# A change to a kernel

A Trainium2 kernel in raw Bass. Each change is traced through the code before it is run; then its result is given, and at the end why.

## The inputs

From the reference program:

~~~python
D_MODEL = 1024
BATCH = 1
SEQ = 512
DEPTH = 2
CHUNK = 64
Q_BLOCK = 128
EPS = 1e-6
MLA_HEADS = 6
MLA_Q_RANK = 256
MLA_KV_RANK = 128
MLA_NOPE = 64
MLA_ROPE = 32
MLA_V = 64
ROPE_THETA = 10000.0
DIFF_HEADS = 6
DIFF_QK = 32
DIFF_V = 2 * DIFF_QK
CH_HEADS = 4
CH_HD = 64
CH_LEFT = 8
CH_BAND = (CH_LEFT + 1) * CHUNK
REL_MAX = 256
N_REL = REL_MAX + CHUNK
MLA_WIDTH = MLA_HEADS * MLA_V
DIFF_WIDTH = DIFF_HEADS * DIFF_V
CH_WIDTH = CH_HEADS * CH_HD
MIX_WIDTH = MLA_WIDTH + DIFF_WIDTH + CH_WIDTH
IN_MLA = MLA_Q_RANK + MLA_KV_RANK + MLA_ROPE
IN_DIFF = 2 * DIFF_HEADS * 2 * DIFF_QK + DIFF_HEADS * DIFF_V
IN_CH = 3 * CH_WIDTH
IN_WIDTH = IN_MLA + IN_DIFF + IN_CH
D_FF = 2816
CONV_W = 3
DEPTH_2 = 1
N_HEADS_ATTN = 8
HEAD_DIM = 64
D_ATTN = N_HEADS_ATTN * HEAD_DIM
D_SSM = D_MODEL // 2
SSM_GROUP = 16
N_SSM_GROUPS = D_SSM // SSM_GROUP
SSM_STATE = 64
DT_MIN = 1e-3
DT_MAX = 1e-1
N_EXPERT_GROUPS = 4
EXPERTS_PER_GROUP = 8
TOP_K = 2
D_EXPERT = D_MODEL // 4
def setup_inputs(seed=0):
    out = dict(first_inputs(seed))
    for name, value in second_inputs(seed + 1).items():
        if name != "x":
            out[name + "_2"] = value
    return out
def setup_inputs(seed=0):
    import zlib
    import numpy as np
    out = dict(_drawn_inputs(seed))
    spreads = {}
    factors = {'mla_q_norm': 3.001,
     'mla_kv_norm': 2.957,
     'diff_norm': 3.172,
     'mla_out_norm': 2.887,
     'chunk_out_norm': 4.49,
     'norm_mix_g_2': 2.827,
     'q_norm_g_2': 7.855,
     'k_norm_g_2': 5.667,
     'ssm_A_re_2': 64.0,
     'ssm_B_im_2': 2.765,
     'ssm_C_re_2': 2.673,
     'b_router_group_2': 29.057,
     'b_router_expert_2': 8.0,
     'ssm_C_im_2': 2.835,
     'norm_ffn_g_2': 3.905}
    for name, (base, spread) in spreads.items():
        noise = np.random.default_rng([zlib.crc32(name.encode()), seed]).standard_normal(out[name].shape)
        drawn = base * np.exp(spread * noise) if base else spread * noise
        out[name] = __import__('jax').numpy.asarray(drawn.astype(out[name].dtype))
    for name, factor in factors.items():
        out[name] = (out[name] * factor).astype(out[name].dtype)
    return out
~~~

## The kernel

This version passes the check below. Parts that the changes do not touch are left out, as marked.

~~~python
import math
from contextlib import ExitStack
import concourse.bass as bass
from concourse import mybir
F32 = mybir.dt.float32
F32R = mybir.dt.float32r
I32 = mybir.dt.int32
ALU = mybir.AluOpType
ACT = mybir.ActivationFunctionType
AX_X = mybir.AxisListType.X
P = 128
T = 512
D = 1024
KD = D // P
NQ = T // P
# ... lines 16 to 21 left out
JF = D_FF // P
MLA_SCALE = (NOPE + ROPE) ** -0.5
DIFF_SCALE = DIFF_QK ** -0.5
CH_SCALE = CH_HD ** -0.5
MASKED = -1e30
VCOLS = DIFF_H * DIFF_V + CH_H * CH_HD
SLOT = 2 * KD * P
RING = 3
FEATURE_BLOCKS = 7
TOKEN_BLOCKS = 3
BLOCKS_PROJ = FEATURE_BLOCKS + TOKEN_BLOCKS
BLOCKS_MLA = 2
BLOCKS_OUT = 4
BLOCKS_FFN_IN = JF
BLOCKS_FFN_OUT = 2 * KD
BLOCK_MLA = BLOCKS_PROJ
BLOCK_OUT = BLOCK_MLA + BLOCKS_MLA
BLOCK_FFN_IN = BLOCK_OUT + BLOCKS_OUT
BLOCK_FFN_OUT = BLOCK_FFN_IN + BLOCKS_FFN_IN
LAYER_BLOCKS = BLOCK_FFN_OUT + BLOCKS_FFN_OUT
assert LAYER_BLOCKS % RING == 0
BODY = 2 * RING
OUT_BUFFER = [n % 3 if n < BLOCKS_FFN_OUT - 2 else n % 2 for n in range(BLOCKS_FFN_OUT)]
ACTS_FIRST = 19
SPLIT_FFN = BLOCKS_PROJ + BLOCKS_OUT
SPLIT_OUT = SPLIT_FFN + JF
SPLITS = SPLIT_OUT + BLOCKS_FFN_OUT
# ... lines 49 to 62 left out
CON = {}
# ... lines 64 to 73 left out
TILE_OF_PAIR = (3, 4, 5, 6, 7, 0, 1, 2)
FIRST_CHUNK = DIFF_H * NQ
FIRST_MLA = FIRST_CHUNK + CH_H * NQ
PBLOCKS = []
# ... lines 78 to 83 left out
HEADS = MLA_H + DIFF_H + CH_H
NMAPS = len(MAPS)
NPB = len(PBLOCKS)
assert NPB == HEADS * NQ
PAIR = 2 * NQ
PAIRS = HEADS // 2
# ... lines 90 to 96 left out
VALUE_LAG = LAG + 2
LAG2 = 3
VALUE_LAG2 = LAG2 + 2
SMALL = [(name, h) for h in range(MLA_H) for name in ("uq", "uk")] + [("uv", tc) for tc in range(NQ)]
# ... lines 101 to 106 stand in the diff
    for t in range(NPB + VALUE_LAG + NQ):
        ahead = t | 1 if t < FIRST_MLA else t
        while scored < NMAPS and (t >= NPB or scored <= max(PBLOCKS[min(ahead, NPB - 1)][3])):
            order.append(("scores", scored))
            scored += 1
        pair, kc = divmod(t - VALUE_LAG - PAIR + 1, PAIR)
        if 0 <= pair < PAIRS and kc < NQ:
            order.append(("heads", pair, kc))
        if LAG <= t < NPB + LAG:
# ... lines 116 to 128 stand in the diff
    out += [("ffn_half", 0), ("ffn_half", 1), ("ffn_out", 0), ("ffn_out", 1)]
    out += [(name, m) for m in range(2, KD) for name in ("ffn_half", "ffn_out")]
# ... lines 131 to 133 left out
PLACE = {name: n + 1 for n, name in enumerate(LAYER_OUT)}
# ... lines 135 to 142 left out
def done(l, *name):
    return l * PER_LAYER + (PER_LAYER + PLACE[name])
# ... lines 145 to 167 left out
SSM = D // 2
SG, SC, SN = 32, 16, 64
ST = SG * SN // P
SPC = 2 * SC
# ... lines 172 to 221 left out
def attention2_order():
    order = []
# ... lines 224 to 284 left out
OUT_NORM_TILES = [(3, 4), (4, 5), (5, 6), (6, 8), (0, 3)]
PLAIN = 2
SPLIT_ORDER = tuple(range(PLAIN, KD)) + tuple(range(PLAIN))
TILE_ORDER = (SPLIT_ORDER, TILE_OF_PAIR, SPLIT_ORDER)
assert TILE_OF_PAIR == tuple(k for lo, hi in OUT_NORM_TILES for k in range(lo, hi))
def build(nc, a, out):
    with ExitStack() as ctx:
        def sb(name, shape, dt=F32):
            return ctx.enter_context(nc.sbuf_tensor(name, shape, dt))
        def sem(name):
            return ctx.enter_context(nc.semaphore(name))
        def second_names(*parts):
            with ExitStack() as place:
                return [place.enter_context(nc.sbuf_tensor(name, shape, dt)) for name, shape, dt in parts]
        x = sb("x", [P, KD, T])
        w_low, ring = [None] * RING, [None] * RING
# ... lines 301 to 310 left out
        gdiff = sb("gdiff", [P, 3])
# ... lines 312 to 316 left out
        (h_low,) = second_names(("h_low", [P, KD, T], F32R))
        h = sb("h", [P, KD, T])
        (w_low[0],) = second_names(("w_low0", [P, SLOT], F32R))
        ring[0] = sb("ring0", [P, SLOT])
        (experts,) = second_names(("experts", [P, EXPERT_SLOTS * EXPERT_WORDS], F32))
        w_high = second_names(("before_w_high", [P, 6 * T], F32), *[(f"w_high{n}", [P, SLOT], F32R) for n in range(2)])[1:]
        spare_high, _, tmp_high = second_names(("spare_high", [P, CH_H, T], F32R), ("between_highs", [P, 10 * T], F32),
                                             ("tmp_high", [P, 2, T], F32R))
        w2_first = second_names(*[(f"w2_first{n}", [P, SLOT], F32R) for n in range(2)])
# ... lines 326 to 328 left out
        trig = extra[:, 4 * T:5 * T]
        pos_i = extra[:, 5 * T:6 * T].bitcast(I32)
# ... lines 331 to 336 stand in the diff
        act_low, _, act_high_first = second_names(
            ("act_low", [P, JF, T], F32R), ("between", [P, 6 * T], F32), ("act_high_first", [P, IN_WORK, T], F32R))
        tail = second_names(("before_tail", [P, 44 * T - 2 * NQ * P - 256], F32), ("tail", [P, 2 * NQ * P + 256], F32))[1]
        work = sb("work", [P, 22 * 1024])
        used = [0]
        def part(words):
            used[0] += words
            assert used[0] <= 22 * 1024
            return work[:, used[0] - words:used[0]]
# ... lines 346 to 352 left out
        pt = [x[:, NQ * n:NQ * (n + 1), :] for n in range(2)]
        pt += [part(NQ * T).rearrange("p (c t) -> p c t", c=NQ) for _ in range(2)]
# ... lines 355 to 365 stand in the diff
        s5r, s5cr, s5ci, s5nci, s5ang, s5sc, s5a, s5b, s5den, s5t = (
            s5[:, 0, :], s5[:, 1, :], s5[:, 2, :], s5[:, 3, :], s5[:, 4:6, :], s5[:, 6:8, :], s5[:, 8:10, :],
            s5[:, 10:12, :], s5[:, 12, :], s5[:, 13:15, :])
        vpow = sb("vpow", [P, 9, 2, ST])
        (wf_split,) = second_names(("wf_split", [P, 2, KD * FH], F32R))
        sb("wf_place", [P, 2, KD * FH])
        cmix_high = second_names(*[(f"cmix_high{n}", [P, T], F32R) for n in range(2)])
        cmix = [sb(f"cmix{n}", [P, ST * SPC]) for n in range(2)]
        (rt_high,) = second_names(("rt_high", [P, 2, T], F32R))
        rt = sb("rt", [P, 9, NQ, NE])
# ... lines 376 to 381 stand in the diff
        joint_gains = s5[:, 18, 0:KD]
        eps_squared = s5[:, 19, 0:1]
        late_square = work[:, 28 * T - 5 * T // 2:28 * T - T // 2]
        assert (EARLY_EXPERTS * EXPERT_WORDS + KD * 2 * DE) - (4 + 1 + 1 + EXTRA_PROBS) * T - P * NQ * (NQ + 1) // 2 == 28 * T - 5 * T // 2
        def square_tiles(i, part=0):
            if i == FFN2:
# ... lines 388 to 393 stand in the diff
        ka = part(FH * T).rearrange("p (h t) -> p h t", h=FH)
        va = part(NQ * FH * FD).rearrange("p (c v) -> p c v", c=NQ)
# ... lines 396 to 453 left out
        bank = [ctx.enter_context(nc.psum_tensor(f"bank{b}", [P, T], F32)) for b in range(8)]
        def c(name, n=None):
            lo, hi = CON[name]
            return con[:, lo:hi] if n is None else con[:, lo + n:lo + n + 1]
        def c2(name, n=None):
            lo, hi = CON2[name]
            return con2[:, lo:hi] if n is None else con2[:, lo + n:lo + n + 1]
        def g(name, n):
            lo = PAR[name][0]
            return par[:, lo + n:lo + n + 1]
        pe_done = sem("pe_done")
# ... lines 465 to 475 left out
        arrived = [sem(f"arrived{s}") for s in range(RING)]
# ... lines 477 to 479 left out
        squares = sem("squares")
# ... lines 481 to 488 left out
        token_out = sem("token_out")
# ... lines 490 to 500 left out
        second_scaled = sem("second_scaled")
        mixed_maps = sem("mixed_maps")
# ... lines 503 to 508 stand in the diff
        x_added = sem("x_added")
        h_rounded = sem("h_rounded")
        h_split = sem("h_split")
        w_rounded = sem("w_rounded")
        w_split = sem("w_split")
# ... lines 514 to 597 left out
        def _(sp):
# ... lines 599 to 610 left out
            for l in range(LAYERS):
# ... lines 612 to 638 left out
                with sp.Fori(1, JF // RING) as r:
                    for s in range(RING):
                        sp.wait_ge(pe_done, r * (2 * RING) + (done(l, "ffn_in", s, 1) - 2 * RING))
                        slot = (BLOCK_FFN_IN + s) % RING
# ... lines 643 to 734 left out
        def _(pe):
            order = []
            def finish(ins, *name):
                order.append(name)
                return ins.then_inc(pe_done, 1)
            def weights(l, n):
                pe.wait_ge(arrived[n % RING], l * (LAYER_BLOCKS // RING * 16) + 16 * (n // RING + 1))
                return ring[n % RING]
            def keep_busy(dst, count):
                for _ in range(count):
                    pe.matmul(dst[:], c("ones"), con[:, 0:T], start=True, stop=True)
            def norm_sum(i, dst, *name, part=0, idle=None):
# ... lines 747 to 752 left out
                finish(pe.matmul(dst[:], c("ones"), pair[(KD - 1) % 2], start=False, stop=True), *name)
            pe.sem_inc(pe_done, PER_LAYER)
            pe.wait_ge(con_in, 16)
            for l in range(LAYERS):
                if l:
                    norm_sum(l * 2, bank[7], "norm", 0, idle=bank[6])
                else:
                    for k in range(KD):
                        pe.wait_ge(squares, squares_at(0, k))
# ... lines 762 to 780 stand in the diff
                        pe.wait_ge(normed, l * (2 * KD) + (norm * KD + k + 1))
                        for s in range(2):
                            ins = pe.matmul(bank[s][:], w[:, (k * 2 + s) * P:(k * 2 + s + 1) * P], h[:, k, :], start=k == 0, stop=False)
                    finish(ins, "plain", norm)
                    pe.wait_ge(w_split, l * SPLITS + (n0 + 1))
                    for k in range(PLAIN, KD):
                        pe.wait_ge(h_split, l * (3 * KD) + (i * KD + k - PLAIN + 1))
                        for s in range(2):
                            ins = three(bank[s][:], w_high[0], w_low[n % RING], slice((k * 2 + s) * P, (k * 2 + s + 1) * P), k, k)
                            if k == KD - 1:
                                finish(ins, *names[s])
                def wait_plain(i, p):
                    if p >= KD - PLAIN:
                        pe.wait_ge(h_split, l * (3 * KD) + (i * KD + p + 1))
                first_two_plain(0, 0, 0, 0, [("feature", 0), ("feature", 1)])
                for n in range(1, FEATURE_BLOCKS):
                    pe.wait_ge(w_split, l * SPLITS + (n + 1))
# ... lines 798 to 813 left out
                def token_tile(b, tc):
# ... lines 815 to 818 left out
                    if tc == 0:
                        pe.wait_ge(w_split, l * SPLITS + (n + 1))
                    if t >= 2:
                        pe.wait_ge(token_out, l * (4 * NQ) + (t - 1))
# ... lines 823 to 829 left out
                def up_tile(name, n):
                    if name == "uq":
                        w = weights(l, BLOCK_MLA)
                        pe.wait_ge(token_out, l * (4 * NQ) + TOKEN_BLOCKS * NQ)
# ... lines 834 to 843 left out
                    else:
                        w = weights(l, BLOCK_MLA + 1)
                        pe.wait_ge(uq_out, l * (2 * MLA_H) + 2 * MLA_H)
                        pe.wait_ge(token_out, l * (4 * NQ) + TOKEN_BLOCKS * NQ + n)
# ... lines 848 to 850 left out
                for name in attention_order():
                    step, n = name[0], name[1]
                    if step == "scores":
# ... lines 854 to 866 left out
                        elif kind == "diff":
# ... lines 868 to 874 left out
                        finish(ins, "scores", n)
                    elif step == "token":
# ... lines 877 to 882 stand in the diff
                            pe.wait_ge(turned, l * NPB + (n - 1))
                        else:
# ... lines 885 to 887 left out
                        else:
                            pe.wait_ge(scaled, l * (NPB - DIFF_H * NQ) + (n - FIRST_CHUNK + 1))
# ... lines 890 to 893 left out
                    else:
                        kind, kc = PBLOCKS[PAIR * n][0], name[2]
                        o = bank[5]
                        if kc == 0:
                            pe.wait_ge(turned, l * NPB + PAIR * (n + 1))
                            pe.wait_ge(token_out, l * (4 * NQ) + (4 * NQ if kind == "mla" else TOKEN_BLOCKS * NQ))
                            if n:
                                pe.wait_ge(head_out, l * PAIRS + n)
                        v_all, first = (vm, DIFF_H + CH_H) if kind == "mla" else (vt, 0)
                        for s_ in range(2):
                            at = (2 * n + s_ - first) * MLA_V
# ... lines 905 to 918 stand in the diff
                        m = 2 * b + s
# ... lines 920 to 926 stand in the diff
                def ffn_in(slot, j, jj, used_up):
                    par_ = jj % 2
                    pe.wait_ge(w_split, j + (l * SPLITS + (SPLIT_FFN + 1)))
                    for s in range(2):
                        if used_up is not None:
                            pe.wait_ge(conv_done, used_up + s)
                        for p, k in enumerate(SPLIT_ORDER):
                            if isinstance(j, int) and j == 1 and s == 0:
                                wait_plain(2, p)
                            ins = three(bank[2 * par_ + s][:], w_high[par_], w_low[slot], slice((k * 2 + s) * P, (k * 2 + s + 1) * P), k, p)
# ... lines 937 to 950 left out
                def ffn_out(m, lo, hi):
                    n = 2 * m + lo // (JF // 2)
                    high, low = w_high[OUT_BUFFER[n]], w_low[(BLOCK_FFN_OUT + n) % RING]
                    dst = bank[4 + m % 2][:]
                    pe.wait_ge(w_split, l * SPLITS + (SPLIT_OUT + n + 1))
# ... lines 956 to 971 left out
                for m in range(2, KD):
                    pe.wait_ge(x_added, l * (2 * KD) + (KD + m - 1))
# ... lines 974 to 980 left out
            def weights2(n):
                pe.wait_ge(arrived[n % RING], RING0 + 16 * (n // RING + 1))
# ... lines 983 to 987 left out
            pe.wait_ge(w_split, U_SPLIT)
            for k in range(KD):
                pe.wait_ge(h_split, H2_SPLITS + k + 1)
# ... lines 991 to 994 left out
            def mid_tile(i):
                name, n = MID_TILES[i][0], B2_MID + i // 2
                high, low = mid_high[i // 2 % 2], w_low[n % RING]
                dst = bank[i % 2]
                if i % 2 == 0:
                    pe.wait_ge(w_split, MID_SPLIT + i // 2)
# ... lines 1001 to 1098 left out
            for name in attention2_order():
                step, n = name[0], name[1]
# ... lines 1101 to 1292 left out
        def _(pool):
# ... lines 1294 to 1317 left out
            def power_table(st):
                def step(ins):
# ... lines 1320 to 1425 left out
        def _(act):
            def root(i):
                act.activation(rstd[:, 0, :], bank[7][:], ACT.Ln, scale=1.0 / D, bias=c("eps")).then_inc(logs, 1)
                act.wait_ge(logs, i + 1)
                act.activation(rstd[:, 1, :], rstd[:, 0, :], ACT.Exp, scale=-0.5).then_inc(rstd_ready, 1)
# ... lines 1431 to 1438 left out
            for k in range(KD):
                act.wait_ge(x_in[k * X_PARTS // KD], 16)
                act.activation(h[:, k, :], x[:, k, :], ACT.Square).then_inc(squares, 1)
            for l in range(LAYERS):
                def round_weights(n, par_, words=SLOT, lo=0, at=l):
                    act.wait_ge(arrived[n % RING], at * (LAYER_BLOCKS // RING * 16) + 16 * (n // RING + 1))
                    act.activation(w_high[par_][:, lo:words], ring[n % RING][:, lo:words], ACT.Copy).then_inc(w_rounded, 1)
# ... lines 1446 to 1450 left out
                for k in TILE_ORDER[0]:
                    act.wait_ge(normed, l * (2 * KD) + (k + 1))
                    act.activation(h_high[:, k, :], h[:, k, :], ACT.Copy).then_inc(h_rounded, 1)
                act.wait_ge(lam_step, l * 5 + 2)
                act.activation(lam[:, 2:4], lam[:, 0:2], ACT.Exp).then_inc(lam_exp, 1)
                if l == 0:
                    act.wait_ge(con2_in, 16)
                    act.activation(s5[:, 15, :], c2("log_dt"), ACT.Exp).then_inc(s5_act, 1)
                for t in range(14):
                    if l == 0 and t == 3:
                        act.wait_ge(s5_step, 2)
                        act.activation(s5r, s5a[:, 0, :], ACT.Exp).then_inc(s5_act, 1)
# ... lines 1463 to 1468 left out
                    if t < 3:
                        act.activation(cqkv[:, t, :], bank[t % 4][:], ACT.Copy).then_inc(feature_out, 1)
                    elif t == 3:
                        act.wait_ge(roped, l * (MLA_H + 2) + 1)
                        act.activation(stat[:, 0, 0:1], c("eps"), ACT.Copy).then_inc(feature_out, 1)
                        act.wait_ge(feature_out, l * 14 + 3)
                        for k in range(3):
                            act.activation(sq3[:, k, :], cqkv[:, k, :], ACT.Square).then_inc(mla_squares, 1)
                    else:
                        scale = 1.0 if 7 <= t < 10 or t >= 12 else (c("diff_q", t - 4) if t < 7 else CH_SCALE)
                        dst = {4: 0, 5: 1, 6: 2, 7: 3, 8: 4, 9: 5, 10: 6, 11: 7, 12: 8, 13: 9}[t]
                        act.activation(qk[:, dst, :], bank[t % 4][:], ACT.Copy, scale=scale).then_inc(feature_out, 1)
                    if t % 2 and t < 13:
                        round_weights((t + 3) // 2, (t + 3) // 2 % 2)
                def mla_roots():
                    act.wait_ge(pe_done, done(l, "sum_q", 0))
                    act.activation(tmp[2][:], bank[4][:], ACT.Ln, scale=1.0 / Q_RANK, bias=c("eps")).then_inc(mla_logs, 1)
                    act.wait_ge(pe_done, done(l, "sum_kv", 0))
                    act.activation(tmp[3][:], bank[3][:], ACT.Ln, scale=1.0 / KV_RANK, bias=c("eps")).then_inc(mla_logs, 1)
                    act.wait_ge(mla_logs, l * 2 + 2)
                    act.activation(tmp[2][:], tmp[2][:], ACT.Exp, scale=-0.5).then_inc(mla_rstd, 1)
                    act.activation(tmp[3][:], tmp[3][:], ACT.Exp, scale=-0.5).then_inc(mla_rstd, 1)
                def up_copy(name, n):
                    act.wait_ge(pe_done, done(l, name, n))
                    if name == "uq":
                        act.activation(qm[0:NOPE, n, :], bank[6][0:NOPE, :], ACT.Copy, scale=MLA_SCALE).then_inc(uq_out, 1)
                    else:
                        act.activation(km[0:NOPE, n, :], bank[6][0:NOPE, :], ACT.Copy).then_inc(uq_out, 1)
                def turn(t):
                    kind, hd, i, maps = PBLOCKS[t]
                    act.wait_ge(pe_done, done(l, "turn", t))
                    pair = t // PAIR
                    if t == 0 and l:
                        act.wait_ge(x_parked, 16 * l)
                    if t == PAIR:
                        act.wait_ge(pe_done, done(l, "token", TOKEN_BLOCKS - 1, NQ - 1))
                    if t % PAIR == 0 and pair >= 2:
                        act.wait_ge(pe_done, done(l, "heads", pair - 2, NQ - 1))
# ... lines 1507 to 1512 stand in the diff
                    t = PBLOCK_OF[u]
                    if u == PBLOCKS[t][3][0] and BETWEEN.get(t - 1, ("",))[0] in ("uq", "uk"):
                        up_copy(*BETWEEN[t - 1])
                    act.wait_ge(maxed, l * NMAPS + (u + 1))
                    act.activation(probs[u % PBUF][:, 0:nk], probs[u % PBUF][:, 0:nk], ACT.Exp, bias=stat[:, 0, u:u + 1],
                                   scale=-1.0, accum_out=rsum[:, u:u + 1]).then_inc(exped, 1)
                    if u < PBLOCKS[t][3][-1]:
                        continue
                    if t == 0:
                        round_weights(FEATURE_BLOCKS + 1, (FEATURE_BLOCKS + 1) % 2)
                    elif t == 2:
                        mla_roots()
# ... lines 1525 to 1530 stand in the diff
                        turn(copied)
# ... lines 1532 to 1555 stand in the diff
                        round_weights(BLOCK_OUT + m // 2 + 2, m // 2 % 2, lo=PLAIN * 2 * P if m == 5 else 0)
                    act.wait_ge(x_added, l * (2 * KD) + (m + 1))
                    square(l * 2 + 1, m)
                round_weights(BLOCK_FFN_IN + 1, 1)
                act.wait_ge(pe_done, done(l, "norm", 1))
                root(l * 2 + 1)
                def conv_tap(j, par_, ready, free):
                    for s in range(2):
# ... lines 1564 to 1566 left out
                        act.activation(conv[2 * par_ + s], bank[2 * par_ + s][:], ACT.Identity,
                                       scale=conv_g(2, s, j), bias=conv_g(3, s, j)).then_inc(conv_base, 1)
# ... lines 1569 to 1576 left out
                for p, k in enumerate(TILE_ORDER[2]):
                    act.wait_ge(normed, l * (2 * KD) + (KD + k + 1))
                    act.activation(h_high[:, k, :], h[:, k, :], ACT.Copy).then_inc(h_rounded, 1)
                words = block_words(BLOCK_FFN_OUT)
                def round_acts(lo, hi):
                    for n in range(lo, hi):
                        act.wait_ge(ffn_act, l * JF + (n + 1))
                        act.activation(act_high[n], act_ff[:, n, :], ACT.Copy).then_inc(act_rounded, 1)
# ... lines 1585 to 1605 left out
                if l + 1 == LAYERS:
                    act.wait_ge(s5_step, S5_STEPS)
                    act.activation(joint_gains, joint_gains, ACT.Ln, bias=c("eps")).then_inc(s5_act, 1)
                    act.wait_ge(s5_act, 4)
                    act.activation(joint_gains, joint_gains, ACT.Exp, scale=0.5).then_inc(s5_act, 1)
                    act.wait_ge(s5_act, 5)
                for m in range(KD):
# ... lines 1613 to 1626 left out
                    act.wait_ge(x_added, l * (2 * KD) + (KD + m + 1))
# ... lines 1628 to 1640 left out
            act.activation(sum_tiles[1], bank[7][:], ACT.Ln, scale=1.0 / D, bias=c("eps")).then_inc(final_log, 1)
# ... lines 1642 to 1740 left out
            for u in range(FH * NQ):
                nk = (u % NQ + 1) * P
                act.wait_ge(maxed2, u + 1)
                act.activation(probs2[:, u % PBUF2, 0:nk], probs2[:, u % PBUF2, 0:nk], ACT.Exp, bias=stat[:, 0, u:u + 1],
                               scale=-1.0, accum_out=rsum[:, u:u + 1]).then_inc(exped2, 1)
# ... lines 1746 to 1810 left out
        def _(dve):
            step = [0]
# ... lines 1813 to 1876 left out
            def s5_factors():
# ... lines 1878 to 1895 left out
                s5_do(dve.tensor_tensor(eps_squared, c("eps"), c("eps"), ALU.mult))
                s5_do(dve.tensor_tensor(joint_gains, c("final_norm"), c("final_norm"), ALU.mult))
                assert made[0] == S5_STEPS
            for l in range(LAYERS):
                def lower(slot, par_, words, count, lo=0):
                    dve.wait_ge(w_rounded, count)
                    dve.tensor_tensor(w_low[slot][:, lo:words], ring[slot][:, lo:words], w_high[par_][:, lo:words],
                                      ALU.subtract).then_inc(w_split, 1)
                def lower_proj(n, l=l):
                    lower(n % RING, n % 2, block_words(n), l * SPLITS + (n + 1), PLAIN * 2 * P if n == 0 and l < LAYERS else 0)
# ... lines 1906 to 1912 stand in the diff
                        if k < KD:
                            dve.scalar_tensor_tensor(h[:, k, :], x[:, k, :], gain(k), rstd[:, 1, :], ALU.mult, ALU.mult)\
                               .then_inc(normed, 1)
                        if k > PLAIN + 1:
                            lower_tile(i, k - 2 - PLAIN)
                    dve.wait_ge(pe_done, done(l, "plain", norm))
                    for p in range(KD - PLAIN, KD):
                        lower_tile(i, p)
# ... lines 1921 to 1933 left out
                dve.tensor_tensor(lam[:, 4:5], lam[:, 3:4], lam[:, 2:3], ALU.subtract).then_inc(lam_step, 1)
                dve.wait_ge(lam_step, l * 5 + 3)
                dve.tensor_tensor(lam[:, 5:6], lam[:, 4:5], g("lam_init", 0), ALU.subtract).then_inc(lam_step, 1)
                lo = PAR["diff_norm"][0]
                dve.tensor_scalar(gdiff[:], par[:, lo:lo + 3], g("one_minus_lam_init", 0), None, ALU.mult).then_inc(lam_step, 1)
# ... lines 1939 to 1963 left out
                def normalise_cqkv():
                    for k in range(3):
                        dve.wait_ge(mla_rstd, l * 2 + (1 if k < 2 else 2))
                        gain = g("q_norm", k) if k < 2 else g("kv_norm", 0)
                        dve.scalar_tensor_tensor(cqkv[:, k, :], cqkv[:, k, :], gain, tmp[2 if k < 2 else 3][:], ALU.mult, ALU.mult)\
                           .then_inc(mla_normed, 1)
                def token_evac(b, tc):
                    nw = block_words(FEATURE_BLOCKS + b) // KD
                    dve.wait_ge(pe_done, done(l, "token", b, tc))
                    dve.tensor_copy(vt[:, tc, b * 256:b * 256 + nw], bank[5 + (b * NQ + tc) % 2][:, 0:nw]).then_inc(token_out, 1)
                def up_evac(name, n):
# ... lines 1975 to 1977 left out
                    else:
                        dve.tensor_copy(vm[:, n, :], bank[6][:, 0:MLA_H * MLA_V]).then_inc(token_out, 1)
                def head_evac(n):
                    dve.wait_ge(pe_done, done(l, "heads", n, NQ - 1))
                    dve.tensor_copy(h[:, TILE_OF_PAIR[n], :], bank[5][:]).then_inc(head_out, 1)
# ... lines 1983 to 1987 left out
                def mix_maps(t):
# ... lines 1989 to 1994 left out
                    dve.wait_ge(inv_step, l * NPB + (t + 1))
                    dve.wait_ge(second_scaled, l * (DIFF_H * NQ) + (t + 1))
                    dve.scalar_tensor_tensor(p0, p0, stat[:, 1, u:u + 1], p1, ALU.mult, ALU.add).then_inc(mixed_maps, 1)
                def biased_minimum(u):
# ... lines 1999 to 2015 left out
                                  "chunk": (rel[:, hd % CH_H, T - nk:T], -1.0)}[kind]
                    dve.tensor_tensor_reduce(dst, near, s, unit, 3.0e38, ALU.add, ALU.min, stat[:, 0, u:u + 1])\
# ... lines 2018 to 2023 stand in the diff
                    if name in ("uq", "uv"):
                        up_evac(name, n)
# ... lines 2026 to 2031 left out
                    elif t == 4:
# ... lines 2033 to 2041 left out
                    while combined < first - 2:
                        mix_maps(combined)
# ... lines 2044 to 2076 stand in the diff
                        add_square(l * 2 + 1, m - 1)
                    if m == 5:
# ... lines 2079 to 2109 left out
                def lower_acts(lo, hi):
                    for n in range(lo, hi):
                        dve.wait_ge(act_rounded, l * JF + (n + 1))
                        dve.tensor_tensor(act_low[:, n, :], act_ff[:, n, :], act_high[n], ALU.subtract).then_inc(act_split, 1)
# ... lines 2114 to 2129 left out
                for m in range(KD):
# ... lines 2131 to 2137 left out
                    dve.tensor_tensor(x[:, m, :], x[:, m, :], bank[4 + m % 2][:], ALU.add).then_inc(x_added, 1)
# ... lines 2139 to 2148 left out
                dve.wait_ge(x_added, l * (2 * KD) + 2 * KD)
                dve.memset(lam[:, 7:8], 0.0).then_inc(layer_end, 1)
            def lower_block(n, high, at):
                dve.wait_ge(w_rounded, at)
                dve.tensor_tensor(w_low[n % RING][:], ring[n % RING][:], high[:], ALU.subtract).then_inc(w_split, 1)
# ... lines 2154 to 2162 left out
            at, slot = 2 * ST * SPC, B2_S % RING
# ... lines 2164 to 2256 left out
            def normalise_qk(t, s_):
                dst = qa if t < 4 else ka
                gain = s5[:, 16, 0:1] if t < 4 else c2("k_gain")
# ... lines 2260 to 2464 left out
            r_do(dve.tensor_scalar(pad[:], c2("index")[:, 0:LISTS], float(2 * T + 1), c2("spare"), ALU.add, ALU.mult))
# ... lines 2466 to 2524 left out
HEAD_EVAC = VALUE_LAG + PAIR + NQ
# ... lines 2526 to 2532 left out
def layout(inputs):
# ... lines 2534 to 2537 left out
    def tiles(w, cols):
# ... lines 2539 to 2573 left out
    for name, src in (("attn_norm", "attn_norm"), ("ffn_norm", "ffn_norm"), ("q_norm", "mla_q_norm"), ("kv_norm", "mla_kv_norm"),
                      ("mla_out", "mla_out_norm"), ("diff_norm", "diff_norm"), ("chunk_out", "chunk_out_norm"),
                      ("conv_b", "ffn_conv_b")):
# ... lines 2577 to 2607 left out
    a["w_out"] = np.stack([tiles(w[:, 256 * n:256 * n + 256], 256) for w in arr("w_out") for n in range(BLOCKS_OUT)])
# ... lines 2609 to 2642 left out
    at, takes = np.array(QUAD_AT + [LISTS - 1])[quad], np.array(SINGLES + [0])[quad]
# ... lines 2644 to 2649 left out
    order = np.r_[ucol:ucol + SSM, 0:fcol]
# ... lines 2651 to 2655 left out
    for gi in range(SG):
        st, half_ = divmod(gi, 2)
        ch0, n0 = gi % 8 * SC, half_ * SN
# ... lines 2659 to 2688 left out
~~~

## The check

Each version is built for the chip and then run in the instruction-level simulator with its race detector on. The run must end, and the outputs must be finite and agree with the reference within bounds. A version can fail by a data race, a semaphore race, a deadlock, NaN or inf, wrong values, a read of memory that it has not written, or a refusal by the build. The simulator fills memory that was never written with NaN and refuses most reads of bytes that still belong to an earlier tile. The race detector takes semaphore waits and drains, with what follows from them, as order. Queue order serves between TensorE's matmuls and transposes, except in the row-tile case below; on another engine it does not order a compute instruction's write after an earlier compute instruction's read, whatever the distance. It also counts as data races, when nothing orders them, two engines on one PSUM bank and 32-partition quadrant, reads included; two matmuls from different row tiles of one tiling mode into one bank and quadrant; and two Pool instructions in which different Q7 cores both read or both write the same 16 partitions, the cores being counted from each operand's start partition. A wait on an engine's compute instruction covers its earlier compute instructions. Most reads of SBUF or PSUM bytes last written under another tensor's name are refused, padding included.

## Change 1, to the kernel above

~~~diff
--- before.py
+++ after.py
@@ -101,6 +101,14 @@
 BETWEEN = {n - 1: ("token", n // NQ, n % NQ) for n in range(TOKEN_BLOCKS * NQ)}
 BETWEEN.update({13 + 2 * n: name for n, name in enumerate(SMALL)})
 assert 13 + 2 * SMALL.index(("uq", MLA_H - 1)) < FIRST_MLA - 4 and TOKEN_BLOCKS * NQ < 13
+OUT_NORM_AT = {46: 0, 48: 1, 50: 2, 57: 3}
+LOGS_AT = {47: 0, 49: 1, 51: 2, 58: 3}
+ROOTS_AT = {48: 0, 50: 1, 52: 2, 59: 3}
+SQUARES_OUT_AT = {41: 0, 42: 1, 43: 2, 46: 3, 53: 4, 61: 5}
+NORMALISE_AT = {50: (0,), 52: (1,), 54: (2,), 61: (3,), 62: (4,)}
+HIGH_OUT_AT = {53: 0, 54: 1, 56: 2, 62: 3, 63: 4}
+LOW_OUT_AT = {55: 0, 57: 1, 59: 2}
+W_OUT_PARTS = {54: 0, 56: 1, 58: 2, 60: 3}
 def attention_order():
     order = [BETWEEN[-1]]
     scored = 0
@@ -116,13 +124,15 @@
             order.append(("turn", t - LAG))
         if t in BETWEEN:
             order.append(BETWEEN[t])
+        if t in OUT_NORM_AT:
+            order.append(("out_norm", OUT_NORM_AT[t]))
     return order
 def layer_outputs():
     out = [("norm", 0), ("plain", 0)]
     out += [("feature", t) for t in range(2 * FEATURE_BLOCKS)]
     out += [("sum_q", 0), ("sum_kv", 0)]
     out += attention_order()
-    out += [("out_norm", n) for n in range(5)]
+    out += [("out_norm", 4)]
     out += [("w_out", m) for m in range(KD)]
     out += [("norm", 1), ("plain", 1)]
     out += [("ffn_in", j, s) for j in range(JF) for s in range(2)]
@@ -331,6 +341,7 @@
         tmp = [extra[:, (2 + EXTRA_PROBS + n) * T:(3 + EXTRA_PROBS + n) * T] for n in range(4)]
         dist = extra[:, (6 + EXTRA_PROBS) * T:]
         h_high = second_names(("before_h_high", [P, H_HIGH_AT * T], F32), ("h_high", [P, KD, T], F32R))[1]
+        o_high = second_names(("before_o_high", [P, 25 * T], F32), ("o_high", [P, KD, T], F32R))[1]
         h2_high, *mid_high, _, us_split, ys_split, mixed_both = second_names(
             ("h2_high", [P, KD, T], F32R), ("mid_high0", [P, SLOT], F32R), ("mid_high1", [P, SLOT], F32R), ("before_us", [P, 4 * T], F32),
             ("us_split", [P, SLOT], F32R), ("ys_split", [P, SLOT], F32R), ("mixed_both", [P, 2 * KD, T], F32R))
@@ -355,11 +366,11 @@
         sq3 = vm.rearrange("p c v -> p (c v)").rearrange("p (c t) -> p c t", c=3)
         rope_tmp = [pos_i.bitcast(F32), rstd[:, 0, :]]
         qkm = work[:, 0:2 * MLA_H * T]
-        osq = work[:, 0:KD * T].rearrange("p (c t) -> p c t", c=KD)
+        osq = [work[:, (18 + n) * T:(19 + n) * T] for n in range(6)]
         act_ff = work[:, 0:JF * T].rearrange("p (c t) -> p c t", c=JF)
         conv = [work[:, (JF + n) * T:(JF + n + 1) * T] for n in range(4)]
         sil = [work[:, (JF + 4 + n) * T:(JF + 5 + n) * T] for n in range(2)]
-        orst = [work[:, (KD + n) * T:(KD + n + 1) * T] for n in range(5)]
+        orst = [work[:, (24 + n) * T:(25 + n) * T] for n in range(4)] + [osq[0]]
         powers = [work[:, (41 + n) * T:(42 + n) * T] for n in range(2)]
         power_tmp = [work[:, 43 * T:43 * T + T // 2], work[:, 43 * T + T // 2:44 * T]]
         s5 = sb("s5", [P, 20, ST])
@@ -376,6 +387,7 @@
         act_high = [act_high_first[:, n, :] for n in range(IN_WORK)] + [spare_high[:, n, :] for n in range(CH_H)]
         act_high += [tmp_high[:, n, :] for n in range(2)] + [v[:] for v in cmix_high] + [rt_high[:, n, :] for n in range(2)]
         act_high += [rstd_high[:]] + [h_high[:, n, :] for n in range(JF - EARLY)]
+        out_tiles = [work[:, (JF + n) * T:(JF + 1 + n) * T] for n in range(3)]
         sum_tiles = [work[:, (JF + 1 + n) * T:(JF + 2 + n) * T] for n in range(5)]
         table_tmp = [work[:, (41 + n) * T:(42 + n) * T] for n in range(3)]
         both_gains = s5[:, 17, 0:KD]
@@ -388,6 +400,8 @@
                 return late_square[:, 0:T], (late_square[:, T:2 * T], rstd[:, 0, :])
             if part:
                 return rstd[:, 0, :], (sum_tiles[3], sum_tiles[4])
+            if i in (1, 3):
+                return out_tiles[0], (out_tiles[1], out_tiles[2])
             return sum_tiles[0], (sum_tiles[1], sum_tiles[2])
         used[0] = 0
         qa = part(FH * T).rearrange("p (h t) -> p h t", h=FH)
@@ -503,6 +517,8 @@
         turned = sem("turned")
         head_out = sem("head_out")
         out_squares = sem("out_squares")
+        out_step = sem("out_step")
+        last_square = sem("last_square")
         out_logs = sem("out_logs")
         out_rstd = sem("out_rstd")
         out_normed = sem("out_normed")
@@ -762,19 +778,29 @@
                         ins = pe.matmul(bank[7][:], c("ones"), h[:, k, :], start=k == 0, stop=k == KD - 1)
                     finish(ins, "norm", 0)
                 keep_busy(bank[6], 2 if l else 3)
-                def three(dst, high, low, at, k, p=None):
+                def three(dst, high, low, at, k, p=None, tiles=h_high):
                     p = k if p is None else p
-                    pe.matmul(dst, high[:, at], h_high[:, k, :], start=p == 0, stop=False)
+                    pe.matmul(dst, high[:, at], tiles[:, k, :], start=p == 0, stop=False)
                     pe.matmul(dst, high[:, at], h_low[:, k, :], start=False, stop=False)
-                    return pe.matmul(dst, low[:, at], h_high[:, k, :], start=False, stop=p == KD - 1)
-                def first_two(i, n0, slot, names, b0=0):
-                    pe.wait_ge(w_split, l * SPLITS + (n0 + 1))
-                    for p, k in enumerate(TILE_ORDER[i]):
-                        pe.wait_ge(h_split, l * (3 * KD) + (i * KD + p + 1))
+                    return pe.matmul(dst, low[:, at], tiles[:, k, :], start=False, stop=p == KD - 1)
+                def out_norm(n):
+                    pe.wait_ge(out_squares, l * 5 + (n + 1))
+                    if n:
+                        pe.wait_ge(out_logs, l * 5 + n)
+                    else:
+                        pe.wait_ge(token_out, l * (4 * NQ) + 4 * NQ)
+                    finish(pe.matmul(bank[6][:], c("block64") if n < 3 else c("ones"), osq[n], start=True, stop=True), "out_norm", n)
+                def first_out():
+                    pe.wait_ge(w_split, l * SPLITS + (BLOCKS_PROJ + 1))
+                    for p, k in enumerate(TILE_ORDER[1]):
+                        pe.wait_ge(h_split, l * (3 * KD) + (KD + p + 1))
+                        if p == 2:
+                            out_norm(4)
                         for s in range(2):
-                            ins = three(bank[b0 + s][:], w_high[0], w_low[slot], slice((k * 2 + s) * P, (k * 2 + s + 1) * P), k, p)
+                            ins = three(bank[s][:], w_high[0], w_low[BLOCK_OUT % RING], slice((k * 2 + s) * P, (k * 2 + s + 1) * P),
+                                        k, p, o_high)
                             if p == KD - 1:
-                                finish(ins, *names[s])
+                                finish(ins, "w_out", s)
                 def first_two_plain(norm, i, n, n0, names):
                     w = weights(l, n)
                     for k in range(PLAIN):
@@ -877,6 +903,8 @@
                         token_tile(*name[1:])
                     elif step in ("uq", "uk", "uv"):
                         up_tile(*name)
+                    elif step == "out_norm":
+                        out_norm(n)
                     elif step == "turn":
                         kind, hd, i, maps = PBLOCKS[n]
                         if n >= 2:
@@ -905,14 +933,7 @@
                             ins = pe.matmul(o[64 * s_:64 * s_ + 64, kc * P:T], v_all[:, kc, at:at + MLA_V],
                                             pt[n % 2 * 2 + s_][:, kc, kc * P:T], start=kc == 0, stop=kc == NQ - 1)
                         finish(ins, "heads", n, kc)
-                for n, (lo, hi) in enumerate(OUT_NORM_TILES):
-                    for k in range(lo, hi):
-                        pe.wait_ge(out_squares, l * KD + (TILE_OF_PAIR.index(k) + 1))
-                        ins = pe.matmul(bank[n][:], c("block64") if hi == lo + 1 else c("ones"), osq[:, k, :],
-                                        start=k == lo, stop=k == hi - 1)
-                    finish(ins, "out_norm", n)
-                keep_busy(bank[7], 6)
-                first_two(1, BLOCKS_PROJ, BLOCK_OUT % RING, [("w_out", 0), ("w_out", 1)], 5)
+                first_out()
                 for b in range(1, BLOCKS_OUT):
                     pe.wait_ge(w_split, l * SPLITS + (BLOCKS_PROJ + b + 1))
                     for s in range(2):
@@ -920,7 +941,7 @@
                         pe.wait_ge(x_added, l * (2 * KD) + (m - 1))
                         for k in range(KD):
                             ins = three(bank[5 + m % 2][:], w_high[b % 2], w_low[(BLOCK_OUT + b) % RING],
-                                        slice((k * 2 + s) * P, (k * 2 + s + 1) * P), k)
+                                        slice((k * 2 + s) * P, (k * 2 + s + 1) * P), k, tiles=o_high)
                         finish(ins, "w_out", m)
                 norm_sum(l * 2 + 1, bank[7], "norm", 1, idle=bank[4])
                 keep_busy(bank[4], 2)
@@ -1507,6 +1528,26 @@
                     act.activation(pt[pair % 2 * 2 + hd % 2][:, 0:i + 1, i * P:(i + 1) * P],
                                    bank[3 + t % 2][:, 0:(i + 1) * P].rearrange("p (c q) -> p c q", q=P),
                                    ACT.Copy).then_inc(turned, 1)
+                def out_log(n):
+                    lo, hi = OUT_NORM_TILES[n]
+                    width = 64 if hi == lo + 1 else (hi - lo) * P
+                    act.wait_ge(pe_done, done(l, "out_norm", n))
+                    act.activation(orst[n][:], bank[6][:], ACT.Ln, scale=1.0 / width, bias=c("eps")).then_inc(out_logs, 1)
+                def out_root(n):
+                    act.wait_ge(out_logs, l * 5 + (n + 1))
+                    act.activation(orst[n][:], orst[n][:], ACT.Exp, scale=-0.5).then_inc(out_rstd, 1)
+                def out_high(p):
+                    if p == 0:
+                        act.wait_ge(pe_done, done(l, "heads", 4, NQ - 1))
+                    act.wait_ge(out_normed, l * KD + (p + 1))
+                    act.activation(o_high[:, TILE_OF_PAIR[p], :], h[:, TILE_OF_PAIR[p], :], ACT.Copy).then_inc(h_rounded, 1)
+                def round_w_out_part(n):
+                    lo, hi = n * T, (n + 1) * T
+                    if n == 0:
+                        act.wait_ge(arrived[BLOCK_OUT % RING], l * (LAYER_BLOCKS // RING * 16) + 16 * (BLOCK_OUT // RING + 1))
+                    ins = act.activation(w_high[0][:, lo:hi], ring[BLOCK_OUT % RING][:, lo:hi], ACT.Copy)
+                    if hi == SLOT:
+                        ins.then_inc(w_rounded, 1)
                 copied = 0
                 for u, (kind, hd, m, i) in enumerate(MAPS):
                     nk = (i + 1) * P
@@ -1525,6 +1566,14 @@
                     elif t == 4:
                         act.wait_ge(pe_done, done(l, *last_use(FEATURE_BLOCKS)))
                         round_weights(BLOCKS_PROJ - 1, (BLOCKS_PROJ - 1) % 2, block_words(BLOCKS_PROJ - 1))
+                    if t in LOGS_AT:
+                        out_log(LOGS_AT[t])
+                    if t in ROOTS_AT:
+                        out_root(ROOTS_AT[t])
+                    if t in W_OUT_PARTS:
+                        round_w_out_part(W_OUT_PARTS[t])
+                    if t in HIGH_OUT_AT:
+                        out_high(HIGH_OUT_AT[t])
                     if kind == "diff" and t % 2 == 0:
                         continue
                     while copied < t - LAG + (3 if kind == "diff" else 2):
@@ -1532,24 +1581,13 @@
                         copied += 1
                 for t in range(copied, NPB):
                     turn(t)
-                round_weights(BLOCK_OUT, 0)
-                for n, k in enumerate(TILE_OF_PAIR):
-                    if n == 0:
-                        act.wait_ge(pe_done, done(l, "heads", PAIRS - 1, NQ - 1))
-                    act.wait_ge(head_out, l * PAIRS + (n + 1))
-                    act.activation(osq[:, k, :], h[:, k, :], ACT.Square).then_inc(out_squares, 1)
-                for n, (lo, hi) in enumerate(OUT_NORM_TILES):
-                    act.wait_ge(pe_done, done(l, "out_norm", n))
-                    width = 64 if hi == lo + 1 else (hi - lo) * P
-                    act.activation(orst[n][:], bank[n][:], ACT.Ln, scale=1.0 / width, bias=c("eps")).then_inc(out_logs, 1)
-                for n in range(5):
-                    act.wait_ge(out_logs, l * 5 + (n + 1))
-                    act.activation(orst[n][:], orst[n][:], ACT.Exp, scale=-0.5).then_inc(out_rstd, 1)
-                for p, k in enumerate(TILE_ORDER[1]):
-                    act.wait_ge(out_normed, l * KD + (p + 1))
-                    act.activation(h_high[:, k, :], h[:, k, :], ACT.Copy).then_inc(h_rounded, 1)
-                    if p == 1:
-                        round_weights(BLOCK_OUT + 1, 1)
+                act.wait_ge(pe_done, done(l, "heads", PAIRS - 1, NQ - 1))
+                act.activation(osq[1], bank[5][:], ACT.Square).then_inc(last_square, 1)
+                round_weights(BLOCK_OUT + 1, 1)
+                out_log(4)
+                out_root(4)
+                for p in range(5, KD):
+                    out_high(p)
                 for m in range(KD):
                     if m in (1, 3, 5):
                         act.wait_ge(pe_done, done(l, "w_out", m))
@@ -1906,7 +1944,7 @@
                 def lower_tile(i, p):
                     k = TILE_ORDER[i][p]
                     dve.wait_ge(h_rounded, l * (3 * KD) + (i * KD + p + 1))
-                    dve.tensor_tensor(h_low[:, k, :], h[:, k, :], h_high[:, k, :], ALU.subtract).then_inc(h_split, 1)
+                    dve.tensor_tensor(h_low[:, k, :], h[:, k, :], (o_high if i == 1 else h_high)[:, k, :], ALU.subtract).then_inc(h_split, 1)
                 def normalise_and_split(norm, i, gain):
                     dve.wait_ge(rstd_ready, l * 2 + (norm + 1))
                     for k in range(KD + 2):
@@ -2018,6 +2056,32 @@
                        .then_inc(maxed, 1)
                 def lower_w_out(b):
                     lower((BLOCK_OUT + b) % RING, b % 2, SLOT, l * SPLITS + (BLOCKS_PROJ + b + 1))
+                def square_out(n):
+                    src = h[:, TILE_OF_PAIR[n], :]
+                    if n < PAIRS - 1:
+                        dve.wait_ge(head_out, l * PAIRS + (n + 1))
+                    if n < 3:
+                        dve.tensor_tensor(osq[n], src, src, ALU.mult).then_inc(out_squares, 1)
+                    elif n in (3, 5):
+                        dve.tensor_tensor(osq[3 if n == 3 else 4], src, src, ALU.mult).then_inc(out_step, 1)
+                    elif n == PAIRS - 1:
+                        dve.wait_ge(last_square, l + 1)
+                        dve.wait_ge(out_step, l * 5 + 5)
+                        dve.tensor_tensor(osq[4], osq[4], osq[1], ALU.add).then_inc(out_squares, 1)
+                    else:
+                        at = l * 5 + (2 if n == 4 else 4)
+                        dve.tensor_tensor(osq[5], src, src, ALU.mult).then_inc(out_step, 1)
+                        dve.wait_ge(out_step, at)
+                        group = osq[3 if n == 4 else 4]
+                        dve.tensor_tensor(group, group, osq[5], ALU.add).then_inc(out_squares if n == 4 else out_step, 1)
+                def normalise_out(p):
+                    k = TILE_OF_PAIR[p]
+                    n = [k in range(lo, hi) for lo, hi in OUT_NORM_TILES].index(True)
+                    if p == KD - 1:
+                        dve.wait_ge(head_out, l * PAIRS + PAIRS)
+                    dve.wait_ge(out_rstd, l * 5 + (n + 1))
+                    gain = g("mla_out", k) if k < 3 else (gdiff[:, k - 3:k - 2] if k < 6 else g("chunk_out", k - 6))
+                    dve.scalar_tensor_tensor(h[:, k, :], h[:, k, :], gain, orst[n][:], ALU.mult, ALU.mult).then_inc(out_normed, 1)
                 inverted = combined = 0
                 for t, (kind, _, _, maps) in enumerate(PBLOCKS):
                     name, n, *rest = BETWEEN.get(t - 1, ("", 0))
@@ -2044,33 +2108,36 @@
                         combined += 1
                     if t >= HEAD_EVAC and (t - HEAD_EVAC) % PAIR < t + 1 - first:
                         head_evac((t - HEAD_EVAC) // PAIR)
+                    if t in SQUARES_OUT_AT:
+                        square_out(SQUARES_OUT_AT[t])
+                    for p in NORMALISE_AT.get(t, ()):
+                        normalise_out(p)
+                    if t in LOW_OUT_AT:
+                        lower_tile(1, LOW_OUT_AT[t])
                 while inverted < NPB:
                     invert_sums(inverted)
                     inverted += 1
-                for n in range((NPB - 1 - HEAD_EVAC) // PAIR + 1, PAIRS):
-                    head_evac(n)
+                lower_tile(1, 3)
+                lower_tile(1, 4)
+                head_evac(6)
+                lower_w_out(0)
+                square_out(6)
+                square_out(7)
+                head_evac(7)
+                lower_w_out(1)
                 def lower_in(j, jj):
                     n = BLOCK_FFN_IN + jj
                     lower(n % RING, jj % 2, SLOT, j + (l * SPLITS + (SPLIT_FFN + 1)),
                           PLAIN * 2 * P if isinstance(j, int) and j == 0 else 0)
-                lower_w_out(0)
-                for n, (lo, hi) in enumerate(OUT_NORM_TILES):
-                    dve.wait_ge(out_rstd, l * 5 + (n + 1))
-                    for k in range(lo, hi):
-                        p = TILE_OF_PAIR.index(k)
-                        gain = g("mla_out", k) if k < 3 else (gdiff[:, k - 3:k - 2] if k < 6 else g("chunk_out", k - 6))
-                        dve.scalar_tensor_tensor(h[:, k, :], h[:, k, :], gain, orst[n][:], ALU.mult, ALU.mult)\
-                           .then_inc(out_normed, 1)
-                        if p >= 2:
-                            lower_tile(1, p - 2)
-                lower_tile(1, KD - 2)
-                lower_tile(1, KD - 1)
-                lower_w_out(1)
+                for p in range(5, KD):
+                    normalise_out(p)
+                for p in range(5, KD):
+                    lower_tile(1, p)
                 for m in range(KD):
                     dve.wait_ge(pe_done, done(l, "w_out", m))
                     if m == 0:
                         dve.wait_ge(x_home, l * 16 + 16)
-                    dve.tensor_tensor(x[:, m, :], x[:, m, :], bank[5 + m % 2][:], ALU.add).then_inc(x_added, 1)
+                    dve.tensor_tensor(x[:, m, :], x[:, m, :], bank[m if m < 2 else 5 + m % 2][:], ALU.add).then_inc(x_added, 1)
                     if m in (1, 3):
                         lower_w_out(m // 2 + 2)
                     if m >= 2:
~~~

### Trace

1. Hunks in order.
- Tables schedule the output-norm steps by block t.
- `attention_order` emits `("out_norm", n)` for n 0..3 after t = 46, 48, 50, 57. `layer_outputs` keeps only `("out_norm", 4)` after it.
- `o_high` is a new second name, 25T past the place of `h_high`'s prefix.
- `osq` becomes six tiles, work 18T..23T. `orst` becomes 24T..27T plus `osq[0]`.
- `out_tiles` (22T..24T) serve norms 1 and 3. New semaphores are `out_step` and `last_square`.
- PE: `three` takes `tiles`; `out_norm` writes bank 6; `first_out` writes banks 0 and 1.
- ACT: `out_log`, `out_root`, `out_high` and `round_w_out_part` are spread over the loop, with a new tail.
- DVE: `square_out`, `normalise_out` and early `lower_tile` calls, with a new tail. The adds for m = 0, 1 read banks 0 and 1.

2. Do the counts per layer agree?
- `out_squares`: n = 0, 1, 2 give 1..3, the n = 4 add gives 4, the n = 7 add gives 5. PE waits `l * 5 + (n + 1)`.
- `out_step`: n = 3 gives 1, the n = 4 product 2 (waits 2), n = 5 gives 3, the n = 6 product 4 (waits 4), its add 5; n = 7 waits 5. Five per layer.
- `h_rounded` and `h_split` for i = 1 run p = 0..4, then 5..7, in order on both engines.
- `w_rounded`: SLOT = 2048 = 4T, so only part 3 increments, giving entry BLOCKS_PROJ+1; `round_weights(BLOCK_OUT + 1, 1)` gives the next. These match `lower_w_out(0)` and `(1)`.
- PE finishes `out_norm` 4 inside `first_out` before either `w_out`, as the list says.

3. Does `out_norm` collide on bank 6? The up tiles use it until SMALL's last entry, at 13 + 2·15 = 43. `out_norm(0)` at 46 waits `token_out` for all of uv, which is the last evacuation. Each later n waits `out_logs, l * 5 + n`, the ACT read of the previous result. `w_out` 3 is next on bank 6; its `h_split` inputs for p = 5..7 follow `out_rstd` 5, hence `out_log(4)`. Ordered.

4. Bank 5 is now read by two engines: ACT's `act.activation(osq[1], bank[5][:], ACT.Square)` and DVE's `head_evac(7)`, both after heads 7. Could both be in flight, which the Trainium skill's PSUM page counts as a collision even for two reads? DVE issues `square_out(7)` first, and that holds `dve.wait_ge(last_square, l + 1)`. `head_evac(7)` is behind that wait, so the ACT read is complete. `w_out` 2 overwrites bank 5 after `w_split` BLOCKS_PROJ+2, and `lower_w_out(1)` follows `head_evac(7)` on DVE. No collision.

5. Banks 0 and 1 held scores. `first_out` begins with the wait for `lower_w_out(0)`, which DVE issues after every block's minimum. The adds read `bank[m if m < 2 else 5 + m % 2]`, matching PE's `bank[s]` and `bank[5 + m % 2]`. PE's `x_added` wait at m = 2 is 1; bank 5 was freed in step 4.

6. What lies under osq, orst and o_high? The work parts at lines 346 to 352 are left out. Known sizes are q/k MLA 12T (`qkm`), qk ten tiles, vt 4·640 words = 5T, vm 3T, cqkv three tiles and pt[2..3] 8T. These total 41T, where `powers` starts. The new windows fit if qk is 18T..27T and vt 28T..32T; this is an inference. Then osq and orst lie in diff/chunk q and k, whose last scores precede block 40. DVE writes at t ≥ 41, and ACT logs come after `pe_done` of `out_norm`. `o_high` tiles 3..7 (28T..32T) would cover vt, and `out_high(0)` waits for heads 4, the last chunk pair. That guard fits.

7. `o_high` tiles 0..2 are 25T..27T, the same bytes as `orst[1..3]`. Are those still read? They serve p = 1..4 only. `out_high(5)` waits `out_normed` 6, and that DVE instruction follows p = 1..4. PE reads only tiles written as `o_high`, each behind `h_split`, so the name check holds.

8. Same-engine hazards on DVE, where queue order does not place a write after a read.
- `osq[5]`: read by the n = 4 add, rewritten at n = 6. The n = 6 call waits `head_out` 7, a later DVE increment, which covers that add.
- `osq[4]`: n = 6 waits 4 and n = 7 waits 5 before rewriting.
- h in `normalise_out`: the `out_rstd` wait follows PE, which followed the squares. p = 7 has no DVE square and gets `head_out` 8 explicitly.
- `h_low` over h: `lower_tile` waits `h_rounded`, which follows `out_normed` and ACT's read.
- ACT's reuse of `osq[1]` and `osq[0]` (as `orst[4]`) follows its logs 1 and 0, hence PE's reads.
- `out_root` in place waits `out_logs`.

9. Is there a cycle? ACT at 47 waits `out_norm` 0 of PE step 46; ACT's turn copy in iteration 46 already needs PE's turn of step 47. PE step 48 waits log 0 from ACT 47, taken before ACT's copies that need PE step 48. DVE at 50, 52, 54 and 61 waits roots from ACT 48, 50, 52 and 59: a lag of two. `head_evac` on DVE likewise trails its PE step by two (HEAD_EVAC against VALUE_LAG). ACT 62 waits DVE 61, before ACT needs anything later.
`square_out(4)` at 53 needs `head_evac(4)`, at 46 + LAG; `square_out(5)` at 61 needs 54 + LAG. So LAG ≤ 7 is required. LAG is left out. The tail's literal 6 and 7 need LAG ≥ 2.

10. The DVE/ACT tail: `head_evac(6)` releases PE heads 7 (`head_out` 7). ACT squares bank 5, DVE passes `square_out(7)`, PE passes `out_norm(4)`, then ACT logs and roots. DVE's `lower_w_out(1)` waits ACT's rounding of block 13, which ACT does before `out_log(4)`. PE has only `lower_tile` 0..1 and `lower_w_out(0)` to pass before `out_norm(4)`, and all are issued earlier. No circle.

11. `w_high[0]` written from t = 54 previously held block 8, used by tokens before step 7. ACT's `pe_done` and `maxed` waits have passed PE's and DVE's reads. Slot 0 is awaited by `arrived` at part 0; the SP loads are left out.

12. `out_tiles` 22T..24T avoid `o_high`, which PE still reads during `w_out`. Their old contents (`osq[4]`, `osq[5]`, `orst[0]`) are finished before `x_added` 1. `norm_sum` and the squares both go through `square_tiles`, so they agree.

13. No fault is found. The riskiest new access is ACT's read of bank 5 beside `head_evac(7)`, closed by `dve.wait_ge(last_square, l + 1)`. What remains is the hidden layout and LAG, both of which the printed numbers fit. The forecast is a pass.

Verdict before the run: it passes the check (chance of passing: 82 in 100).

### Result

The version passed the check. It also gave the right result on a Trainium2 chip.

## Why change 1 passed

A near version failed with a data race:

~~~text
RaceCondition: Single-core race (core 0)
WRITE(work) without proper synchronization with prior op READ(o_high) which is PE instruction #1020, but this WRITE is only synchronized with PE instructions through #1017.
Prior Instruction I-2271 :  PE Matmult out=[dt.float32@bank5_set:[[512, 128], [1, 512]]] in=[dt.float32r@o_high_set:[[4096, 128], [1, 512]], dt.float32r@w_low1_set:[[2048, 128], [1, 128]]] start_tensor_calc=False stop_tensor_calc=False tile_size=(128, 128) tile_position=(0, 0) 
[cut]
~~~

From that version to this one:

~~~diff
--- before.py
+++ after.py
@@ -388,4 +388,5 @@
         act_high += [tmp_high[:, n, :] for n in range(2)] + [v[:] for v in cmix_high] + [rt_high[:, n, :] for n in range(2)]
         act_high += [rstd_high[:]] + [h_high[:, n, :] for n in range(JF - EARLY)]
+        out_tiles = [work[:, (JF + n) * T:(JF + 1 + n) * T] for n in range(3)]
         sum_tiles = [work[:, (JF + 1 + n) * T:(JF + 2 + n) * T] for n in range(5)]
         table_tmp = [work[:, (41 + n) * T:(42 + n) * T] for n in range(3)]
@@ -400,4 +401,6 @@
             if part:
                 return rstd[:, 0, :], (sum_tiles[3], sum_tiles[4])
+            if i in (1, 3):
+                return out_tiles[0], (out_tiles[1], out_tiles[2])
             return sum_tiles[0], (sum_tiles[1], sum_tiles[2])
         used[0] = 0
~~~

The easiest place to break is the scratch for the second norm's squares, filled while PE still runs the `w_out` matmuls. `o_high` begins after `before_o_high` of 25T and has 8 tiles; the message shows that it shares bytes with `work`, so it covers `work` 25T up to 33T. With JF = 22, `sum_tiles` starts at 23T, and its third tile, 25T up to 26T, is `o_high` tile 0.

The near version had no `if i in (1, 3)` branch, so these squares went there. Its message sets a WRITE of `work` against PE #1020, a READ of `o_high` with `w_low1` into bank 5. Block 13 uses `w_low[1]`, and m = 2 uses bank 5, so this is `w_out` 2. The write was ordered only through #1017, likely the last matmul of `w_out` 1. The pair is likely the third square tile against `o_high` tile 0.

Here `return out_tiles[0], (out_tiles[1], out_tiles[2])` uses 22T up to 25T, which ends where `o_high` begins. No wait is added: the bytes are now disjoint. The rule, that a write must be ordered after another engine's earlier read, comes from the check and the message. Before the change the same matmuls read `h_high`; its offset `H_HIGH_AT` is not printed.

The trace in hindsight. Step 12 decided it: it closes the real risk, `out_tiles` against `o_high`, though step 13 ranks bank 5 as riskier.

Step 10 is false in "only `lower_tile` 0..1": `first_out` waits for `h_split` at p = 2 before it calls `out_norm(4)`, so tiles 0..2 are needed. The third is also issued earlier, so no circle arises.

Step 6 inferred the layout of `work`, step 9 left LAG at 2 to 7 without its value, step 11 left the slot loads open, and step 12 took `norm_sum`'s use of `square_tiles` from lines left out. The pass settles that these raise no fault in the simulator, and the chip gave the right result; neither prints the layout or LAG.

To carry over. When an operand of long-running matmuls moves into a shared work area under a second name, recompute the tile ranges of every scratch list written before those matmuls end, and check that each is disjoint, waits for the last read, or has its last use ordered before the operand is written there, as `orst[1..3]` in step 7.
